# A change to a kernel

A Trainium2 kernel in raw Bass. Each change is traced through the code before it is run; then its result is given, and at the end why.

## The inputs

From the reference program:

~~~python
D_MODEL = 1024
BATCH = 1
SEQ = 256
DEPTH = 2
EPS = 1e-6
D_FF = -(-8 * D_MODEL // (3 * 256)) * 256
POOL_WINDOWS = (2, 4, 8, 16)
POOL_WIDTH = D_MODEL // 2
POOL_GROUP = POOL_WIDTH // len(POOL_WINDOWS)
HGRN_HEADS = 4
HGRN_DK = 128
HGRN_DV = (D_MODEL // 2) // HGRN_HEADS
HGRN_CHUNK = 64
HGRN_KW = HGRN_HEADS * HGRN_DK
HGRN_VW = HGRN_HEADS * HGRN_DV
HYB_IN = POOL_WIDTH + 2 * HGRN_KW + 2 * HGRN_VW
HYB_OUT = POOL_WIDTH + HGRN_VW
DIL_GROUPS = ((128, 1), (512, 4), (2048, 16))
ATT_HEADS_PER_GROUP = 8
ATT_HEAD_DIM = 64
ATT_GROUP_WIDTH = ATT_HEADS_PER_GROUP * ATT_HEAD_DIM
N_ATT_HEADS = len(DIL_GROUPS) * ATT_HEADS_PER_GROUP
ATT_QKV = 3 * len(DIL_GROUPS) * ATT_GROUP_WIDTH
ATT_OUT = ATT_GROUP_WIDTH
REL_BUCKETS = 32
REL_MAX_DIST = 2048
N_HYB = (DEPTH + 1) // 2
N_ATT = DEPTH // 2
D_MIX = D_MODEL
FOX_HEADS = 8
FOX_HEAD_DIM = 64
FOX_WIDTH = FOX_HEADS * FOX_HEAD_DIM
Q_BLOCK = 128
S5_WIDTH = D_MIX - FOX_WIDTH
S5_GROUP = 16
S5_STATE = 64
def setup_inputs(seed=0):
    out = dict(first_inputs(seed))
    for name, value in second_inputs(seed + 1).items():
        if name != "x":
            out[name + "_2"] = value
    return out
def setup_inputs(seed=0):
    import zlib
    import numpy as np
    out = dict(_drawn_inputs(seed))
    spreads = {}
    factors = {'s5_a_re_2': 64.0,
     's5_a_im_2': 33.464,
     's5_log_dt_2': 41.136,
     's5_b_re_2': 40.496,
     's5_b_im_2': 38.424,
     's5_c_re_2': 51.176,
     's5_c_im_2': 43.112,
     's5_b_glu_2': 52.529,
     'mlstm_conv_b_2': 27.375,
     'mlstm_i_bias_2': 36.987,
     'moe_b_group_2': 22.079,
     'moe_b_expert_2': 26.955}
    for name, (base, spread) in spreads.items():
        noise = np.random.default_rng([zlib.crc32(name.encode()), seed]).standard_normal(out[name].shape)
        drawn = base * np.exp(spread * noise) if base else spread * noise
        out[name] = jnp.asarray(drawn.astype(out[name].dtype))
    for name, factor in factors.items():
        out[name] = (out[name] * factor).astype(out[name].dtype)
    return out
~~~

## The kernel

This version passes the check below. Parts that the changes do not touch are left out, as marked.

~~~python
import math
from contextlib import ExitStack
import numpy as np
import concourse.bass as bass
from concourse import mybir
ALU = mybir.AluOpType
ACTF = mybir.ActivationFunctionType
F32 = mybir.dt.float32
F32R = mybir.dt.float32r
I32 = mybir.dt.int32
AX = mybir.AxisListType
P = 128
S = 256
D = 1024
NEG = -1.0e30
NF = 11
NRAW = 4
NSPLIT = 5
LOOK = 3
# ... lines 20 to 39 left out
    out, at = {}, 0
# ... lines 41 to 48 left out
def weight_plan():
# ... lines 50 to 55 left out
        for at, count in ranges:
# ... lines 57 to 70 left out
    for l in range(2):
# ... lines 72 to 90 left out
        first["ffn", l] = len(out)
        pairs([("ffn_w_in", (l,), i * 256) for i in range(NF)],
              [("ffn_w_in", (l,), 2816 + i * 256) for i in range(NF)],
              [("ffn_w_out", (l,), i * 256) for i in range(NF)])
# ... lines 95 to 114 left out
PLAN, FIRST = weight_plan()
# ... lines 116 to 121 left out
MLS_AT = {
    0: (("q", 1, 0), ("q", 1, 1)), 1: (("k", 1, 0), ("k", 1, 1)), 2: (("v", 1, 0), ("v", 1, 1)),
    3: (("q", 2, 0), ("q", 2, 1)), 4: (("k", 2, 0), ("k", 2, 1)), 5: (("v", 2, 0),), 6: (("v", 2, 1),),
    7: (("q", 3, 0), ("q", 3, 1)), 8: (("k", 3, 0), ("k", 3, 1)), 9: (("o", 1, 0),), 10: (("o", 1, 1),),
# ... lines 126 to 131 stand in the diff
ADA_BEHIND_LEVELS = (32, 33, 34, 35)
def ada_plan():
    step, total, end = {}, {}, {}
    at = 1
# ... lines 136 to 145 stand in the diff
        last = pieces[7]
        if part == 2 and p != 3:
            last = max(last, FIRST[STAGES[n]] + ROWS_LOADED + 8)
# ... lines 149 to 151 left out
        at = last + (4 if p < 5 else 5)
    return step, total, end
ADA_STEP, ADA_TOTAL, ADA_END = ada_plan()
# ... lines 155 to 158 left out
def ada_places():
    piece = {x: n for n, xs in ADA_STEP.items() for x in xs}
    piece.update((x, 22) for x in ADA_BEHIND_LEVELS)
    place, count, before, load = [], [], [], {}
    times, last = {}, {}
    for x in range(96):
# ... lines 165 to 176 left out
        times[i] = times.get(i, 0) + 1
        place.append(i)
        count.append(times[i])
        before.append(last.get(i))
        if x >= 20:
            early = piece[x] - (9 if 24 <= x < 28 else 3 if 28 <= x < 32 else 8 if 32 <= x < 40 else 6)
            if 22 <= i < 28:
                early = max(early, FIRST["ffn", 0])
# ... lines 185 to 189 left out
    place, count, before = [], [], []
# ... lines 191 to 207 left out
        self.sem, self.n = sem, 0
class Own:
    def __init__(self, e, sig):
        self.e, self.sig, self.last = e, sig, None
    def __call__(self, ins, sig=None):
        sig = sig or self.sig
# ... lines 214 to 217 left out
    def frees(self, ins, u):
        sem, n = u.free
        ins.then_inc(sem, 1)
        self.last = (sem, n)
        return self.last
    def wait(self, at=None):
        sem, n = at or self.last
        self.e.wait_ge(sem, n)
class Use:
    def __init__(self, b, fill, free, before, piece):
        self.b, self.fill, self.free, self.before, self.piece = b, fill, free, before, piece
class Ring:
    def __init__(self, base, fill, free):
        self.base, self.fill, self.free = base, fill, free
        size = len(fill)
        self.i, self.filled, self.freed, self.prior, self.uses = 0, [0] * size, [0] * size, [None] * size, {}
    def take(self, tag, piece, k=1, fill=None, free=None):
# ... lines 235 to 237 left out
        before = []
# ... lines 239 to 248 left out
        u = Use(self.base + b, fill, free, before, piece)
# ... lines 250 to 252 left out
        self.uses[tag] = u
        return u
def v3(ap, n):
    return ap.rearrange("p (a b) -> p a b", a=n)
def v4(ap, n, m):
    return ap.rearrange("p (a b c) -> p a b c", a=n, b=m)
# ... lines 259 to 264 left out
        self.t, self.at, self.end = t, at, end
    def take(self, n):
        at = self.at
# ... lines 268 to 270 left out
def build(nc, a, out):
    ctx = ExitStack()
    with ctx:
        def sb(name, cols, dt=F32):
            return ctx.enter_context(nc.sbuf_tensor(name, [P, cols], dt))
# ... lines 276 to 280 left out
                return t
        def sig(name):
            return Sig(ctx.enter_context(nc.semaphore(name)))
# ... lines 284 to 291 stand in the diff
        GL = sb("GL", 2048, F32R)
        ACC = sb("ACC", 1024)
        AD = sb("AD", 2048)
        T1R = rounded("T1R", 2048)
        T1 = sb("T1", 2048)
        T2R = rounded("T2R", 2048)
        T2 = sb("T2", 2048)
        RS = sb("RS", 1024)
        WR = sb("WR", NRAW * 1024)
        WH = sb("WH", NSPLIT * 1024, F32R)
        WL = sb("WL", NSPLIT * 1024, F32R)
        ARR = rounded("ARR", ARENA)
        AR = sb("AR", ARENA)
        MC = sb("MC", 168)
        SM = sb("SM", 800)
        CT = sb("CT", CN)
        PR = sb("PR", PN)
# ... lines 309 to 318 left out
        s_sq, s_t2, s_xl, s_diag, s_mu = (sig(f"s_{n}_made") for n in ("sq", "t2", "xl", "diag", "mu"))
        s_xn, s_v, s_y, s_upd, s_fin = (sig(f"s_{n}_made") for n in ("xn", "v", "y", "upd", "fin"))
        s_gh, s_gl = sig("s_gh_made"), sig("s_gl_made")
        ring = Ring(0, [sig(f"s_bank{i}_filled").sem for i in range(4)], [sig(f"s_bank{i}_free").sem for i in range(4)])
# ... lines 323 to 329 left out
            return PR[0:p, at + a0:at + a0 + n]
        def cst(name, a0=0, n=None, p=P):
            at, w = CO[name]
# ... lines 333 to 339 stand in the diff
        post_row = (T1[:, 1536:2048], T2[:, 1536:2048])
        ln_g, ln_b = AD[:, 0:1024], AD[:, 1024:2048]
        csil, csil_d = SM[:, 8:16], SM[:, 0:8]
        st_post, st_pre, st_ln = (MC[:, 96 + 24 * i:120 + 24 * i] for i in range(3))
        def bank(b, lo=0, hi=512, p=P, p0=0):
            t = PSA if b < 4 else PSB
            o = (b % 4) * 512
# ... lines 347 to 352 stand in the diff
            return ident[0:k, i:i + 1].to_broadcast([k, P])
        def raw_slot(n):
            x = RAW_PLACE[n]
# ... lines 356 to 361 left out
        def used(n):
            stage = sum(1 for x in ends if x <= n)
            if n + 1 in ends:
                return s_y.sem, 4 * (stage + 1)
            return s_used.sem, n + 1 - stage
        GLB, at = {}, 0
        for name, n in (("hyb", 3), (("ffn", 0), NF), ("att", 2), (("ffn", 1), NF), ("fox", 4), (("moe", 0), NTURN),
# ... lines 369 to 371 left out
        STAGE = {n: i for i, n in enumerate(FIRST)}
        SPLIT = {n: i for i, n in enumerate(x for x in FIRST if x[0] != "moe")}
# ... lines 374 to 382 left out
        poolw = v3(T2[:, 0:512], 4)
# ... lines 384 to 391 left out
        tmps = {j: [v3(AR[:, x + 512 * i:x + 512 * i + 512], 2) for i in range(2)] for j, x in tmp_at.items()}
# ... lines 393 to 397 left out
        apts = [T2[:, 768:1536], r.take(768)]
        aSb = [T1[:, 0:768], T1[:, 768:1536], T2[:, 0:768]]
# ... lines 400 to 414 left out
        Br, Bi, sGr, sGi = (v3(x, 4) for x in (T1[:, 0:1024], T1[:, 1024:2048], T2[:, 0:1024], T2[:, 1024:2048]))
        sHr, Nn = v3(RS[:, :], 4), v3(ACC[:, :], 4)
        fq_at, fk_at = (tuple(v3(x[:, 1024 * y:1024 * y + 1024], 4) for y in range(2)) for x in (GHF, GLF))
# ... lines 418 to 433 left out
        r = Region(AR, r.at, 15376)
        epick = [r.take(256) for _ in range(2)]
        upper = r.take(128)
# ... lines 437 to 442 stand in the diff
            return SM[:, sm_at[0] - n:sm_at[0]]
        rl = v3(SM[:, 600:640], 2)
        r_m1, r_g4, r_ex, r_sm, r_ow, r_gv = (small(2), v3(small(8), 2), v3(small(8), 2), small(2), v3(small(16), 2),
                                              small(2))
        r_oh, r_o1 = r_ow[:, :, 0:4], r_ow[:, :, 4:8]
        r_order, r_mg = small(4), small(2)
        r_sel, r_es = v4(small(32), 2, 4), v3(small(8), 2)
        r_e1, r_o2, r_l2 = small(2), v3(small(8), 2), v3(small(8), 2)
        r_e2, r_p2, r_w1, r_w2 = small(2), small(2), small(2), small(2)
        sm_at[0] = 64
        r_c, r_zero, r_end, r_base, r_le = (small(4) for _ in range(5))
        r_qq, r_q, r_a, r_tf = v3(small(8), 2), small(2), small(1), small(NJOB)
        etab = [small(8) for _ in range(2)]
        eshare_at = sm_at[0]
        eshare = v4(small(32), 2, 4)
        ecount = [eshare[:, 0, 0, :]] + [small(4) for _ in range(NJOB - 2)] + [eshare[:, 1, 3, :]]
        r_tile, r_job = small(NJOB).bitcast(I32), small(NJOB).bitcast(I32)
# ... lines 460 to 463 left out
        s_csil, s_dif, s_lev, s_sqh = (sig(f"s_{n}_made") for n in ("csil", "dif", "level", "sqh"))
        s_rh, s_yh, s_e0, s_gates = (sig(f"s_{n}_made") for n in ("rh", "yh", "e0", "gates"))
        s_ahyb, s_brows = sig("s_hyb_act"), sig("s_brow_made")
        s_neg, s_exp, s_val, s_td = (sig(f"s_{n}_made") for n in ("neg", "exp", "val", "td"))
        s_s5a, s_s5d, s_s5b, s_s5p = sig("s_s5_act"), sig("s_s5_dve"), sig("s_s5_blk"), sig("s_s5_pool")
        s_trig, s_ang, s_grot, s_ys = (sig(f"s_{n}_made") for n in ("trig", "ang", "grot", "ys"))
        s_rows = sig("s_headrows_made")
        s_lsa, s_lsd, s_cpos = sig("s_logsig_act"), sig("s_logsig_dve"), sig("s_cpos_made")
# ... lines 472 to 477 stand in the diff
        s_eol = sig("s_eout_low_made")
        s_heads = sig("s_heads_turned")
        s_ta, s_lg, s_upa = (sig(f"s_{n}_made") for n in ("first_t2", "logits", "first_upd"))
        s_oh, s_gam, s_pick, s_xhj, s_xlj = (sig(f"s_{n}_made") for n in ("onehot", "groups", "pick", "xhj", "xlj"))
        s_sil, s_acc, s_eout, s_xp = (sig(f"s_{n}_made") for n in ("sil", "acc", "eout", "xp"))
        s_mix, s_share, s_ecount = (sig(f"s_{n}_made") for n in ("mix", "share", "ecount"))
# ... lines 484 to 489 left out
        def _(e):
            taken = [0]
            def mm(o, l, r, start, stop, skip=False):
                return e.matmul(o, l, r, start=start, stop=stop, skip_group_check=skip)
# ... lines 494 to 497 left out
            def use(tag, k=1, of=ring, fill=None, free=None):
                u = of.take(tag, taken[0] - 1, k, fill, free)
                for sem, n in u.before:
                    e.wait_ge(sem, n)
                return u
# ... lines 503 to 508 left out
            def ada_total(p):
                n, part = ADA_PARTS[p]
                acc = accs[p == 1]
                u = use(("ada", p), 2 if part == 2 else 1, of=ada_ring(p))
# ... lines 513 to 520 left out
            def piece():
                n = taken[0]
                if n in ADA_TOTAL:
                    ada_total(ADA_TOTAL[n])
                taken[0] += 1
                e.wait_ge(s_lo.sem, n + 1)
                return n, hi_slot(n), lo_slot(n)
            def half_of_features(u, half, stage):
                n, h, l = piece()
                h, l = v3(h, 4), v3(l, 4)
                for f in range(2):
                    for k in range(4):
                        kk = 4 * half + k
                        if n - FIRST[stage] < 2 and f == 0:
                            e.wait_ge(s_xl.sem, 8 * SPLIT[stage] + kk + 1)
                        t = mm3(bank(u.b, f * 256, f * 256 + 256), h[:, k, f * P:(f + 1) * P],
                                l[:, k, f * P:(f + 1) * P], xh[:, kk, :], xl[:, kk, :],
                                half == f == k == 0, kk == 7)
                t.then_inc(used(n)[0], 1)
            def features(tag, stage, free=None):
                u = use(tag, fill=used(taken[0] + 1), free=free)
# ... lines 542 to 547 stand in the diff
                u.piece = n
                h, l = v3(h, 8), v3(l, 8)
                for k in range(8):
                    if n == FIRST[stage]:
                        e.wait_ge(s_xl.sem, 8 * SPLIT[stage] + k + 1)
                    t = mm3(bank(u.b, 0, 256), h[:, k, :], l[:, k, :], xh[:, k, :], xl[:, k, :], k == 0, k == 7)
                t.then_inc(used(n)[0], 1)
            def half_of_tokens(u, half):
                n, h, l = piece()
                h, l = v3(h, 4), v3(l, 4)
                for m in range(2):
                    for k in range(4):
                        kk = 4 * half + k
                        sl = slice(m * P, (m + 1) * P)
                        t = mm3(bank(u.b, m * 256, m * 256 + 256), xh[:, kk, sl], xl[:, kk, sl], h[:, k, :],
                                l[:, k, :], half == m == k == 0, kk == 7)
                t.then_inc(used(n)[0], 1)
            def tokens(tag):
                u = use(tag, fill=used(taken[0] + 1))
                u.piece = taken[0] + 1
                half_of_tokens(u, 0)
                half_of_tokens(u, 1)
            def down(i, made, first, last, bank_of=lambda b: 4 + b):
                n, h, l = piece()
# ... lines 572 to 597 left out
            def into_features(stage, src, by, ready, each=1):
                st = STAGE[stage]
                for j in range(8):
                    o = j % each * 256
                    if o == 0:
                        u = use(("tp", st, j), free=(s_t2.sem, 8 * st + j + each))
# ... lines 604 to 610 left out
            def into_features_by_tiles(st, by, ready, between):
                us = [use(("tp", st, j), free=(s_t2.sem, 8 * st + j + 2)) for j in range(0, 8, 2)]
# ... lines 613 to 675 left out
            def turn(i, src, n, made):
                u = use(("pt", i), 1 if n <= 4 else 2, of=pring)
                e.wait_ge(*made)
                for x in range(n):
                    t = e.transpose(bank(u.b + x // 4, (x % 4) * P, (x % 4) * P + P), src[:, x * P:(x + 1) * P], ident)
                t.then_inc(u.fill[0], 1)
            def turn_out(stage, src, tiles):
                us = [use((stage, "tf", f), free=(s_gl.sem, GLB[stage] + f // 2 + 1)) for f in range(0, 4, 2)]
                for m in range(2):
                    e.wait_ge(s_ot.sem, tiles + m + 1)
# ... lines 686 to 749 left out
            u = use("cross")
# ... lines 751 to 754 left out
            u = use("o", 2)
            e.wait_ge(*ring.uses["cross"].free)
            e.wait_ge(*pring.uses["lev", 7, 1].free)
            o = PSA[:, u.b * 512:u.b * 512 + 1024]
# ... lines 759 to 767 left out
            u = use("ss")
# ... lines 769 to 774 left out
            u = use("rb", 2, free=(s_yh.sem, 1))
            e.wait_ge(s_rh.sem, 1)
            for hd in range(4):
                t = mm(PSA[:, u.b * 512 + hd * 256:u.b * 512 + hd * 256 + 256], row_of(hd, 4), T2[0:4, 768:1024],
# ... lines 779 to 782 left out
                down(s, 2, False, False)
            down_by_tiles(range(6, 8), [3, 3], True)
            pre(1)
# ... lines 786 to 794 stand in the diff
                            aside(-1)
                            wait_sums_read(STAGE[stage])
                        if i < n - 1:
# ... lines 798 to 802 left out
            def bias_rows(at):
                if at == 4:
                    u = use("brow")
# ... lines 806 to 808 left out
            gated(("ffn", 0), NF, bias_rows)
# ... lines 810 to 815 left out
            def att_scores(i):
                h, qt = divmod(i, 2)
                n = (qt + 1) * P
                if i % 4 == 0:
                    e.wait_ge(*ring.uses["q", h // 2, 2].free)
                    e.wait_ge(*ring.uses["k", h // 2, 2].free)
                u = use(("as", i), 2)
                at = score_at(u, qt)
                for g in (0, 2, 1) if qt else (0, 1, 2):
                    tile, o = g * 4 + h // 2, (h + g // 2) % 2 * 64
                    t = mm(PSA[:, at + g * n:at + g * n + n],
                           aqf[o:o + 64, tile, qt * P:qt * P + P], akf[o:o + 64, tile, 0:n], True, True, skip=True)
                t.then_inc(u.fill[0], 1)
            def att_value(i):
                h, qt = divmod(i, 2)
                n = 3 * (qt + 1)
                if i % 8 == 0:
                    e.wait_ge(*ring.uses["v", i // 8, 2].free)
                e.wait_ge(*pring.uses["pt", i].free)
                for x in range(n):
                    g, kt = divmod(x, qt + 1)
                    c = g * 512 + h * 64
                    o = qt * 256 + h % 4 * 64
                    t = mm(bank(4 + h // 4, o, o + 64), apts[i % 2][:, x * P:(x + 1) * P], avt[:, kt, c:c + 64],
                           x == 0, x == n - 1)
                t.then_inc(s_val.sem, 1)
# ... lines 842 to 845 left out
                att_project("v", 0, g)
            wait_sums_read(STAGE["att"])
            def turn_heads(g):
                if g:
                    e.wait_ge(s_gl.sem, GLB["att"] + 1)
                for m in range(2):
                    e.wait_ge(s_ot.sem, 2 * g + m + 1)
                    for f in range(2):
                        at = m * 512 + (2 * g + f) * P
                        t = e.transpose(bank(4, f * 256 + m * P, f * 256 + m * P + P), aot[:, at:at + P], ident)
                t.then_inc(s_heads.sem, 1)
            def att_sums(b):
                return ring.uses["adown", b].b
            early = []
            def early_rows(m, x):
                if not early:
                    early.extend(piece() for _ in range(2))
                    e.wait_ge(s_gl.sem, GLB["att"] + 1)
                if x == 0:
                    for b in (2 * m, 2 * m + 1):
                        use(("adown", b), fill=(s_y.sem, 4 * STAGE["att"] + b + 1), free=(s_xn.sem, 8 + b + 1))
                n, h, l = early[x]
                for half in range(2):
                    fs, ts = slice(half * 512, half * 512 + 512), slice(m * P, m * P + P)
# ... lines 870 to 890 stand in the diff
            down_by_tiles(range(2, 4), [GLB["att"] + 2] * 2, True, att_sums)
            pre(3)
            def s5_blocks(at):
                for k, (where, src) in enumerate(((15, lambda r, i: blk[:, r * 512 + i * P:r * 512 + i * P + P]),
                                                  (27, lambda r, i: v4(blk, 2, 4)[:, r, i, :]))):
                    if at == where:
                        e.wait_ge(s_s5b.sem, 1 + k)
                        for r in range(2):
                            u = use(("s5t", k, r))
# ... lines 900 to 902 left out
            gated(("ffn", 1), NF, s5_blocks)
            into_features_by_tiles(STAGE["fox"], None, [(s_xn.sem, 14), (s_xn.sem, 16)], 9)
            u = use("fgate")
            e.wait_ge(s_foxg.sem, 16)
            for k in range(8):
                e.wait_ge(s_t2.sem, 8 * STAGE["fox"] + k + 1)
                t = mm(bank(u.b, 0, 256, p=8), foxg[:, k, :], t2[:, k, :], k == 0, k == 7)
            t.then_inc(u.fill[0], 1)
            def s5_in(i):
                for pair in range(2):
                    us = [use(("s5b", i, 2 * pair + x)) for x in range(2)]
# ... lines 914 to 919 left out
            def s5_out(i):
                u = use(("s5y", i))
                e.wait_ge(s_grot.sem, i + 1)
                for x, (r, src) in enumerate(((0, sHr), (0, Nn), (1, sC[i]), (1, sS[i]))):
                    for jj in range(4):
                        t = mm(bank(u.b, 0, 256, p=32, p0=32 * jj), CTt[r][:, i, 32 * jj:32 * jj + 32], src[:, jj, :],
                               x == 0, x == 3, skip=True)
# ... lines 927 to 945 left out
            wait_sums_read(STAGE["fox"])
            e.wait_ge(s_rows.sem, 4)
            def fox_scores(i):
# ... lines 949 to 952 left out
                u = use(("fs", i), free=(s_exp.sem, 16 + i + 1))
                mm(bank(u.b, n - P, n), ident, cst("causal"), True, False, skip=True)
                t = mm(bank(u.b, 0, n), fq_at[h % 2][:, h // 2, qt * P:qt * P + P], fk_at[h % 2][:, h // 2, 0:n],
                       False, True, skip=True)
                t.then_inc(u.fill[0], 1)
            fox_scores(0)
            for i in range(18):
# ... lines 960 to 967 left out
                if 1 <= i <= 16:
                    turn(16 + i - 1, fSb[(i - 1) % 3], (i - 1) % 2 + 1, (s_exp.sem, 16 + i))
# ... lines 970 to 1012 left out
            def gather(l, tile):
                u = use((("moe", l), "in", tile), 2, free=(s_xlj.sem, 4 * l + 2 * tile + 2))
# ... lines 1015 to 1029 left out
            def moe(l):
                stage = ("moe", l)
                def gate_and_up(u, i, part):
# ... lines 1033 to 1044 left out
                    for k in range(2):
                        kk = 2 * part + k
                        t = mm3(bank(u.b), jh[:, kk, :], jl[:, kk, :], h[:, k, :], lo[:, k, :], kk == 0, kk == 7)
                    t.then_inc(used(n)[0], 1)
                def turn_product(i):
                    u = use((stage, "turned", i), free=(s_gl.sem, GLB[stage] + i + 1))
# ... lines 1051 to 1054 left out
                def expert_down(i):
                    j, x = divmod(i, 4)
                    if x == 0:
                        wait_sums_read(STAGE[stage])
                        if j >= 2:
                            e.wait_ge(s_eol.sem, 2 * NJOB * l + 2 * j - 2)
                    for kk in range(2):
# ... lines 1062 to 1070 left out
                        if i < NTURN - 1 or kk == 0:
                            t.then_inc(used(n)[0], 1)
                def open_back(b):
                    use((stage, "back", b), fill=(s_y.sem, 4 * STAGE[stage] + b + 1),
# ... lines 1075 to 1122 left out
            u = use("mgate", free=(s_mg.sem, 2))
            e.wait_ge(s_mlsg.sem, 64)
            for k in range(8):
                e.wait_ge(s_t2.sem, 8 * STAGE["mls"] + k + 1)
# ... lines 1127 to 1170 left out
            wait_sums_read(STAGE["mls"])
            def mls_sums(b):
                return ring.uses["mdown", b].b
            for i in range(18):
                if i < 16:
                    mls_scores(i)
                if i == 16:
                    for b in range(4):
                        use(("mdown", b), fill=(s_y.sem, 4 * STAGE["mls"] + b + 1), free=(s_v.sem, 8 + b + 1))
# ... lines 1180 to 1184 left out
                if 1 <= i <= 16:
                    turn(32 + i - 1, mSb[(i - 1) % 3], (i - 1) % 2 + 1, (s_msb.sem, i))
# ... lines 1187 to 1194 left out
        def _(e):
            A = Own(e, s_act)
            high, known = [0], [0]
            def act(o, i, f, bias=0.0, scale=1.0, accum=None):
                if accum is None:
                    return e.activation(o, i, f, bias=bias, scale=scale)
                return e.activation(o, i, f, bias=bias, scale=scale, accum_out=accum)
            def hi_to(n):
                while high[0] <= min(n, KNOWN[known[0]]):
                    m = high[0]
                    high[0] += 1
                    e.wait_ge(s_raw[RAW_PLACE[m]].sem, 16 * RAW_COUNT[m])
                    if m >= NSPLIT:
                        sem, k = used(m - NSPLIT)
                        e.wait_ge(sem, k)
                    A(e.copy(hi_slot(m), raw_slot(m)), s_hi)
            def filled(u):
                if u.piece >= 0:
                    hi_to(u.piece + LOOK)
                e.wait_ge(*u.fill)
            def stage_done(stage, j):
                hi_to(ends[STAGE[stage]] - 1 + LOOK)
                e.wait_ge(s_y.sem, 4 * STAGE[stage] + j + 1)
# ... lines 1218 to 1269 left out
            def keep_turned(i, n, dst, val):
# ... lines 1271 to 1275 left out
                e.copy(dst[:, 0:n * P], PSB[:, o:o + n * P]).then_inc(u.free[0], 1)
# ... lines 1277 to 1284 left out
            A(act(h_e0, h_e0, ACTF.Exp), s_ahyb)
# ... lines 1286 to 1288 left out
            for s in range(2):
                u = ring.uses["q", s]
                filled(u)
                A.frees(act(Qh[:, s * 512:(s + 1) * 512], bank(u.b), ACTF.Silu), u)
            for s in range(2):
                u = ring.uses["f", s]
                filled(u)
                act(Fh[:, s * 512:(s + 1) * 512], bank(u.b), ACTF.Sigmoid)
                A.frees(act(Kh[:, s * 512:(s + 1) * 512], bank(u.b), ACTF.Sigmoid, scale=-1.0), u)
            for s in range(2):
                u = ring.uses["pp", s]
                filled(u)
                act(YP[:, 2 * s, :], bank(u.b, 0, 256), ACTF.Copy, scale=par("pscale", 2 * s, 1))
                A.frees(act(YP[:, 2 * s + 1, :], bank(u.b, 256, 512), ACTF.Copy, scale=par("pscale", 2 * s + 1, 1)), u)
            A.wait()
            A(e.copy(gh[:, 0:4, :], YP), s_gh)
            for s in range(2):
# ... lines 1306 to 1308 left out
                A.frees(e.copy(hVt[:, :, s * 256:(s + 1) * 256], v3(bank(u.b), 2)), u)
            for s in range(2):
                u = ring.uses["g", s]
                filled(u)
                A.frees(act(Sg[:, s * 512:(s + 1) * 512], bank(u.b), ACTF.Silu), u)
            u = ring.uses["cross"]
            filled(u)
            A.frees(e.copy(A2, v3(bank(u.b), 4)), u)
            u = ring.uses["o"]
            filled(u)
            A(act(T1[:, 0:1024], PSA[:, u.b * 512:u.b * 512 + 1024], ACTF.Square), s_sqh)
            hi_to(ring.uses["rb"].piece + LOOK)
            e.wait_ge(s_yh.sem, 1)
            for x in (4, 6):
                A(e.copy(gh[:, x:x + 2, :], v3(YH, 4)[:, x - 4:x - 2, :]), s_gh)
# ... lines 1324 to 1338 stand in the diff
                A(e.copy(gh[:, 2 * (i % 2):2 * (i % 2) + 2, :], tmps[STAGE[stage]][i % 2]), s_gh)
            for i in range(NF):
                gate(("ffn", 0), i)
                high_of(("ffn", 0), i)
            post(1, ("ffn", 0))
            pre(2)
            def query(p, g):
                u = ring.uses["q", p, g]
                filled(u)
                A.frees(act(aqf[:, g * 4 + p, :], bank(u.b, 0, 256), ACTF.Copy, scale=0.125), u)
            def high_heads(g):
                e.wait_ge(s_heads.sem, g + 1)
                A(e.copy(gh[:, 2 * g:2 * g + 2, :], v3(bank(4), 2)), s_gh)
            for g in range(3):
                query(0, g)
            for i in range(17):
                if i < 16:
                    h, qt = divmod(i, 2)
                    c = 8 * qt + h
                    hi_to(ring.uses["as", i].piece + LOOK)
                    sbf = aSb[i % 3][:, 0:3 * P * (qt + 1)]
                    e.wait_ge(s_neg.sem, i + 1)
                    A(act(sbf, sbf, ACTF.Exp, bias=mx[:, c:c + 1], accum=den[:, c:c + 1]), s_exp)
                for kind, p, g in ATT_BESIDE.get(i, ()):
                    if kind == "q":
                        query(p, g)
# ... lines 1365 to 1373 stand in the diff
            s_dt, s_mag, s_th, s_nn, s_cs, s_sn = s5c[0:6]
            half = cst("half", 0, 1)
            for i in range(NF):
                gate(("ffn", 1), i)
                if i == 0:
                    A(act(s_dt, par("ldt"), ACTF.Exp), s_s5a)
                if i == 3:
                    e.wait_ge(s_s5d.sem, 1)
                    A(act(s_mag, s_mag, ACTF.Exp), s_s5a)
                    e.wait_ge(s_s5d.sem, 2)
                    act(s_sn, s_th, ACTF.Sin)
                    A(act(s_cs, s_th, ACTF.Abs))
                    A.wait()
                    A(act(s_cs, s_cs, ACTF.Sin, scale=-1.0, bias=half), s_s5a)
                for k, where, dst in ((0, 5, BT), (1, 9, CTt)):
                    if i == where:
                        for r in range(2):
# ... lines 1391 to 1393 left out
                            A.frees(e.copy(dst[r], v3(bank(u.b), 4)), u)
                if i >= 7:
                    e.wait_ge(s_ang.sem, i - 6)
                    A(act(sC[i - 7], sS[i - 7], ACTF.Abs))
                    A.wait()
                    act(sS[i - 7], sS[i - 7], ACTF.Sin)
                    A(act(sC[i - 7], sC[i - 7], ACTF.Sin, scale=-1.0, bias=half), s_trig)
                high_of(("ffn", 1), i)
            post(3, ("ffn", 1))
            for x in (GHF, GLF):
                A(act(v3(x[:, :], 16), ident.unsqueeze(1).to_broadcast([P, 16, P]), ACTF.Copy, scale=0.0))
            A.wait()
            for j in range(8):
                keep_features(STAGE["fox"], j, 1.0, 0.0)
            def log_sigmoid(k, x):
                e.wait_ge(s_lsd.sem, k + 1)
                A(act(x, x, ACTF.Exp))
# ... lines 1411 to 1490 left out
            def moe(l):
# ... lines 1492 to 1514 left out
                def keep_sums(j):
                    n = FIRST[stage] + 24 * j + (27 if j < NJOB - 1 else 23)
                    hi_to(n + LOOK)
                    for half in range(2):
                        if half and j < NJOB - 1:
                            e.wait_ge(*used(n))
# ... lines 1521 to 1635 left out
        def _(e):
# ... lines 1637 to 1645 left out
            def tt(o, i, j, op):
                return e.tensor_tensor(o, i, j, op)
# ... lines 1648 to 1663 left out
            def filled(u):
                if u.piece >= 0:
                    lo_to(u.piece + LOOK)
                e.wait_ge(*u.fill)
            def stage_done(stage, j):
                lo_to(ends[STAGE[stage]] - 2 + LOOK)
                e.wait_ge(s_y.sem, 4 * STAGE[stage] + j + 1)
# ... lines 1671 to 1918 left out
            for li, h in enumerate(levels):
# ... lines 1920 to 1938 left out
                for half, u in enumerate(us):
                    dst = Am[:, 4 * half:4 * half + 4, :]
                    if h == 0:
                        V.frees(tt(dst, v3(bank(u.b), 4), rep(ident, 4), ALU.mult), u)
                    else:
                        mask = cst("hm", (li - 1) * P, P).bitcast(I32)
                        V.frees(e.copy_predicated(dst, rep(mask, 4), v3(bank(u.b), 4)), u)
# ... lines 1946 to 1949 left out
            v, y, t = (T2[0:4, 512 + 256 * i:768 + 256 * i] for i in range(3))
            filled(ss)
            V.frees(ts(v, bank(ss.b, 0, 256, p=4), 1e-6, None, ALU.add), ss)
            rsqrt(v, y, t, s_rh)
            e.wait_ge(*ring.uses["g", 1].free)
            V.frees(stt(YH, PSA[:, o.b * 512:o.b * 512 + 1024], par("onorm"), Sg, ALU.mult, ALU.mult), o)
# ... lines 1956 to 1958 left out
            t = tt(YH, YH, PSA[:, u.b * 512:u.b * 512 + 1024], ALU.mult)
            V(t, s_yh)
            for k, x in enumerate((4, 6)):
                low_of(2 + k, x, x + 2, v3(YH, 4)[:, x - 4:x - 2, :])
# ... lines 1963 to 1972 stand in the diff
            for i in range(NF):
                product(("ffn", 0), i)
                low_of_product(("ffn", 0), i)
                if i == 1:
                    u = ring.uses["brow"]
                    filled(u)
                    V.frees(tt(brow, bank(u.b, 0, 384, p=24), aux2[0:24, 384:768], ALU.add), u)
                    V.wait()
                    V(e.tensor_copy(brow[:, 0:1], brow[:, 0:1]), s_brows)
            post(1, ("ffn", 0))
# ... lines 1983 to 1986 left out
            def normalize_out(o_, units):
                for qt in range(2):
                    e.wait_ge(s_exp.sem, units - 1 + qt)
# ... lines 1990 to 1992 left out
                    V(tt(v3(o_[:, qt * 512:(qt + 1) * 512], 8), v3(bank(4 + qt), 8),
                         wide(rd[:, 8 * qt:8 * qt + 8], 64), ALU.mult), s_ot)
            def normalize_heads(g):
                for qt in range(2):
                    at = slice(8 * qt + 4 * g, 8 * qt + 4 * g + 4)
                    e.wait_ge(s_exp.sem, 8 * g + 7 + qt)
# ... lines 1999 to 2001 left out
                    V(tt(v3(aot[:, qt * 512 + g * 256:qt * 512 + g * 256 + 256], 4), v3(bank(4 + g, qt * 256, qt * 256 + 256), 4),
                         wide(rd[:, at], 64), ALU.mult), s_ot)
            def low_heads(g):
                low_of(GLB["att"] + g + 1, 2 * g, 2 * g + 2, v3(bank(4), 2))
# ... lines 2006 to 2010 left out
            def key_or_value(kind, x, g):
                u = ring.uses[kind, x, g]
                filled(u)
                if kind == "k":
                    V.frees(e.tensor_copy(akf[:, g * 4 + x, :], bank(u.b, 0, 256)), u)
                else:
                    c = g * 512 + x * 256
                    V.frees(e.tensor_copy(avt[:, :, c:c + 256], v3(bank(u.b), 2)), u)
# ... lines 2019 to 2022 left out
            for i in range(16):
# ... lines 2024 to 2026 left out
                sbf = aSb[i % 3][:, 0:3 * n]
# ... lines 2028 to 2032 left out
                V.frees(tt(v3(sbf, 3), v3(PSA[:, at:at + 3 * n], 3), bias_of(h, n), ALU.add), u)
                V.wait()
                V(e.tensor_reduce(mx[:, c:c + 1], sbf, AX.X, ALU.max, negate=True), s_neg)
                for kind, x, g in ATT_BESIDE.get(i, ()):
                    if kind != "q":
# ... lines 2038 to 2046 stand in the diff
            pre(3)
            def reduce_angle(x, n):
                c1 = 6.28125
# ... lines 2050 to 2289 left out
                V(ts(r_tile, cst("tt", 0, NJOB), r_a, None, ALU.is_gt))
# ... lines 2291 to 2334 left out
                    V(ts(epick[tile][:, m * P:m * P + P], cst("tt", 0, P), r_q[:, m:m + 1], -float(P * tile),
                         ALU.subtract, ALU.is_equal), s_pick)
# ... lines 2337 to 2475 left out
        def _(e):
            def load_raw(n):
# ... lines 2478 to 2481 left out
                if kind in "mn" and n == FIRST["moe", at[0]] + NRAW:
                    e.wait_ge(s_y.sem, 4 * STAGE["moe", at[0]])
# ... lines 2484 to 2509 left out
            def load_ada(x):
                n, part = ADA_PARTS[x // 8]
                k, i = x % 8, ADA_PLACE[x]
                if ADA_BEFORE[x] in ADA_BY_PE:
                    e.wait_ge(s_xl.sem, 8)
# ... lines 2515 to 2527 left out
            def gate_rows(n):
                e.wait_ge(s_xl.sem, 8 * (n + 1))
# ... lines 2530 to 2556 left out
            e.wait_ge(s_xl.sem, 8)
# ... lines 2558 to 2598 left out
        at, n = CO[name]
# ... lines 2600 to 2643 left out
        at, n = PO[name]
# ... lines 2645 to 2671 left out
    at = AO["relb"][0]
# ... lines 2673 to 2691 left out
~~~

## The check

Each version is built for the chip and then run in the instruction-level simulator with its race detector on. The run must end, and the outputs must be finite and agree with the reference within bounds. A version can fail by a data race, a semaphore race, a deadlock, NaN or inf, wrong values, a read of memory that it has not written, or a refusal by the build. The simulator fills memory that was never written with NaN and refuses most reads of bytes that still belong to an earlier tile.

## Change 1, to the kernel above

~~~diff
--- before.py
+++ after.py
@@ -126,6 +126,7 @@
     11: (("v", 3, 0), ("v", 3, 1)), 12: (("o", 2, 0),), 13: (("o", 2, 1),), 14: (("o", 3, 0),), 15: (("o", 3, 1),),
 }
 MLS_SILUS = {2: 1, 5: 2, 10: 3}
+WIDE_FFN = (("ffn", 0),)
 STAGES = list(FIRST)
 ADA_PARTS = [(0, 1), (0, 0), (1, 1), (0, 2), (1, 0), (2, 1), (2, 0), (1, 2), (3, 1), (3, 0), (2, 2), (3, 2)]
 ROWS_LOADED = 12
@@ -136,10 +137,11 @@
     for p in range(2, 12):
         n, part = ADA_PARTS[p]
         if p == 5:
-            at = FIRST["ffn", 0] + 2
+            at = FIRST["ffn", 0] + 6
         if p == 10:
             at = FIRST["att"] + 2
-        pieces = {3: (12, 12, 13, 13, 16, 17, 17, 18), 4: (22, 22, 22, 22, 23, 24, 25, 26)}.get(p, range(at, at + 8))
+        pieces = {3: (12, 12, 13, 13, 16, 17, 17, 18), 4: (22, 22, 22, 22, 23, 24, 25, 26),
+                  9: (82, 83, 84, 85, 86, 87, 88, 88)}.get(p, range(at, at + 8))
         for k in range(8):
             if 8 * p + k not in ADA_BEHIND_LEVELS:
                 step.setdefault(pieces[k], []).append(8 * p + k)
@@ -284,8 +286,7 @@
         PSA = ctx.enter_context(nc.psum_tensor("PSA", [P, 2048], F32))
         PSB = ctx.enter_context(nc.psum_tensor("PSB", [P, 2048], F32))
         XT = sb("XT", 2048)
-        XH = sb("XH", 2048, F32R)
-        XL = sb("XL", 2048, F32R)
+        XHL = sb("XHL", 4096, F32R)
         GHF = plain("GHF", 2048)
         GH = sb("GH", 2048, F32R)
         GLF = plain("GLF", 2048)
@@ -333,7 +334,8 @@
             n = w - a0 if n is None else n
             return CT[0:p, at + a0:at + a0 + n]
         ident, onesd = cst("ident"), cst("onesd")
-        xh, xl = v3(XH[:, :], 8), v3(XL[:, :], 8)
+        xhl = v4(XHL[:, :], 2, 8)
+        xh, xl = xhl[:, 0], xhl[:, 1]
         gh, gl = v3(GH[:, :], 8), v3(GL[:, :], 8)
         t2 = v3(T2[:, :], 8)
         junk, diag = T2[:, :], v3(T2[:, 1792:2048], 2)
@@ -347,6 +349,8 @@
             return t[p0:p0 + p, o + lo:o + hi]
         def quarter(t, b):
             return t[:, 512 * b:512 * b + 512]
+        def parts_of(u):
+            return tuple(v4(PSA[:, u.b * 512:u.b * 512 + 1024], 2, 2)[:, :, x] for x in range(2))
         def score_at(u, qt):
             return u.b * 512 + (0 if qt else 256)
         def row_of(i, k):
@@ -437,6 +441,7 @@
         emix = [(v3(GH[:, 1024:2048], 8), v3(GL[:, 1024:2048], 8)), (v3(T1R[:, 0:1024], 8), v3(T1R[:, 1024:2048], 8))]
         eouts.append((ARR[:, r.at:r.at + 1024], ARR[:, r.at + 1024:r.at + 2048]))
         eraw = [r.take(1024) for _ in range(NFAR)]
+        up_sum = v3(T2[:, 1024:1536], 2)
         sm_at = [640]
         def small(n):
             sm_at[0] += n
@@ -472,6 +477,7 @@
         s_glua, s_pad, s_conv, s_silu = (sig(f"s_{n}_made") for n in ("glua", "pad", "conv", "silu"))
         s_md, s_msb, s_mg, s_mh = (sig(f"s_{n}_made") for n in ("mdec", "msb", "mg", "mh"))
         s_open = sig("s_gates_open")
+        s_small, s_fsil, s_prod = (sig(f"s_ffn_{n}_made") for n in ("small", "silu", "product"))
         s_rd, s_ra = sig("s_route_dve"), sig("s_route_act")
         s_s5r = sig("s_s5_read")
         s_ot, s_rx, s_glum, s_em = (sig(f"s_{n}_made") for n in ("ot", "route", "glum", "em"))
@@ -542,6 +548,23 @@
                 u.piece = taken[0] + 1
                 half_of_features(u, 0, stage)
                 half_of_features(u, 1, stage)
+            def wide_half(u, half, stage):
+                n, h, l = piece()
+                h, l = v3(h, 4), v3(l, 4)
+                for f in range(2):
+                    large_and_small = v3(bank(u.b + f), 2)
+                    for k in range(4):
+                        kk = 4 * half + k
+                        if n - FIRST[stage] < 2 and f == 0:
+                            e.wait_ge(s_xl.sem, 8 * SPLIT[stage] + kk + 1)
+                        mm(large_and_small, h[:, k, f * P:(f + 1) * P], xhl[:, :, kk, :], half == k == 0, kk == 7, skip=True)
+                        t = mm(large_and_small[:, 1, :], l[:, k, f * P:(f + 1) * P], xh[:, kk, :], False, kk == 7, skip=True)
+                t.then_inc(used(n)[0], 1)
+            def wide_features(tag, stage):
+                u = use(tag, 2, fill=used(taken[0] + 1))
+                u.piece = taken[0] + 1
+                wide_half(u, 0, stage)
+                wide_half(u, 1, stage)
             def column(tag, stage):
                 u = use(tag, fill=used(taken[0]))
                 n, h, l = piece()
@@ -786,9 +809,9 @@
             def gated(stage, n, aside):
                 for i in range(n + 1):
                     if i < n:
-                        features((stage, "g", i), stage)
+                        (wide_features if stage in WIDE_FFN else features)((stage, "g", i), stage)
                         aside(3 * i)
-                        features((stage, "u", i), stage)
+                        (wide_features if stage in WIDE_FFN and i < n - 1 else features)((stage, "u", i), stage)
                         aside(3 * i + 1)
                     if i:
                         if i == 1:
@@ -870,21 +893,21 @@
                     t = mm3(bank(att_sums(2 * m + half)), gh[:, x, ts], gl[:, x, ts], h[:, fs], l[:, fs], x == 0, False)
                 if m:
                     t.then_inc(s_used.sem, 1)
-            for i in range(18):
-                if i < 16:
-                    att_scores(i)
+            for i in range(16):
+                att_scores(i)
                 if i >= 2:
                     att_value(i - 2)
                 for x in ATT_BESIDE.get(i, ()):
                     att_project(*x)
-                if i == 16:
-                    early_rows(0, 0)
-                if 1 <= i <= 16:
+                if i:
                     turn(i - 1, aSb[(i - 1) % 3], 3 * ((i - 1) % 2 + 1), (s_exp.sem, i))
-                if i == 13:
+                if i == 12:
                     turn_heads(0)
-                if i == 16:
-                    early_rows(0, 1)
+            early_rows(0, 0)
+            turn(15, aSb[0], 6, (s_exp.sem, 16))
+            att_value(14)
+            att_value(15)
+            early_rows(0, 1)
             early_rows(1, 0)
             turn_heads(1)
             early_rows(1, 1)
@@ -1324,15 +1347,29 @@
             post(0, "hyb")
             pre(1)
             def gate(stage, i):
-                u = ring.uses[stage, "g", i]
+                u, tmp = ring.uses[stage, "g", i], tmps[STAGE[stage]][i % 2]
                 filled(u)
                 if i >= 2:
                     e.wait_ge(s_gl.sem, GLB[stage] + i - 1)
-                A.frees(act(tmps[STAGE[stage]][i % 2], v3(bank(u.b), 2), ACTF.Silu), u)
+                if stage not in WIDE_FFN:
+                    A.frees(act(tmp, v3(bank(u.b), 2), ACTF.Silu), u)
+                    return
+                A(e.copy(tmp, parts_of(u)[1]), s_small)
+                hi_to(u.piece + LOOK + 1)
+                e.wait_ge(*u.free)
+                A(act(tmp, tmp, ACTF.Silu), s_fsil)
             def high_of(stage, i):
                 u = ring.uses[stage, "u", i]
                 hi_to(u.piece + LOOK)
-                e.wait_ge(*u.free)
+                if stage in WIDE_FFN and i < NF - 1:
+                    e.wait_ge(*u.fill)
+                    if i:
+                        e.wait_ge(s_prod.sem, i)
+                    A(e.copy(up_sum, parts_of(u)[1]), s_small)
+                    hi_to(u.piece + LOOK + 1)
+                    e.wait_ge(s_prod.sem, i + 1)
+                else:
+                    e.wait_ge(*u.free)
                 if i >= 2:
                     sem, n = used(FIRST[stage] + 6 * (i - 2) + 9)
                     e.wait_ge(sem, n)
@@ -1365,9 +1402,8 @@
                 if i:
                     keep_turned(i - 1, 3 * ((i - 1) % 2 + 1), apts[(i - 1) % 2], i - 2)
                 if i == 12:
+                    high_heads(0)
                     hi_to(ends[2] - 1)
-                if i == 14:
-                    high_heads(0)
             high_heads(1)
             post(2, "att")
             pre(3)
@@ -1963,10 +1999,23 @@
             post(0, "hyb")
             pre(1)
             def product(stage, i):
-                u = ring.uses[stage, "u", i]
+                g, u, tmp = ring.uses[stage, "g", i], ring.uses[stage, "u", i], tmps[STAGE[stage]][i % 2]
+                if stage in WIDE_FFN:
+                    filled(g)
+                    e.wait_ge(s_small.sem, 2 * i + 1)
+                    V.frees(tt(tmp, parts_of(g)[0], tmp, ALU.add), g)
                 filled(u)
-                e.wait_ge(*ring.uses[stage, "g", i].free)
-                tmp = tmps[STAGE[stage]][i % 2]
+                if stage in WIDE_FFN and i < NF - 1:
+                    e.wait_ge(s_small.sem, 2 * i + 2)
+                    V.frees(tt(up_sum, parts_of(u)[0], up_sum, ALU.add), u)
+                    e.wait_ge(s_fsil.sem, i + 1)
+                    V.wait()
+                    V(tt(tmp, tmp, up_sum, ALU.mult), s_prod)
+                    return
+                if stage in WIDE_FFN:
+                    e.wait_ge(s_fsil.sem, i + 1)
+                else:
+                    e.wait_ge(*g.free)
                 V.frees(tt(tmp, tmp, v3(bank(u.b), 2), ALU.mult), u)
             def low_of_product(stage, i):
                 low_of(GLB[stage] + i + 1, 2 * (i % 2), 2 * (i % 2) + 2, tmps[STAGE[stage]][i % 2])
@@ -2038,9 +2087,10 @@
                         key_or_value(kind, x, g)
                 if i == 11:
                     normalize_heads(0)
+                if i == 13:
+                    low_heads(0)
                 if i == 14:
                     lo_to(ends[2] - 1)
-                    low_heads(0)
             normalize_heads(1)
             low_heads(1)
             post(2, "att")
~~~

### Trace

1. The hunks, in order.
 - `WIDE_FFN` names the stage `("ffn", 0)`.
 - `ada_plan`: part 5 starts at `FIRST["ffn", 0] + 6`, and part 9 gets explicit pieces ending `88, 88`.
 - `XH` and `XL` become one `XHL` of 4096 columns, with `xh`, `xl` as views.
 - `parts_of(u)` views two PSA banks.
 - `up_sum` is `T2[:, 1024:1536]`.
 - New semaphores: `s_small`, `s_fsil`, `s_prod`.
 - PE: `wide_half` and `wide_features` use two ring banks per tag; `gated` selects them, keeping the last "u" narrow.
 - PE attention: 16 trips, `turn_heads(0)` at 12, and a rewritten tail.
 - ACT: `gate` and `high_of` split; `high_heads(0)` moves to 12.
 - DVE: `product` split; `low_heads(0)` moves to 13.

2. `XHL`: 2048 + 2048 columns become 4096, so there is no growth. `v4(XHL, 2, 8)` is [P,2,8,256], so `xhl[:, 0]` is [P,8,256] as before. `xhl[:, :, kk, :]` is [P,2,256] with a step of 2048 elements along the partition. That is 512 moving columns, the limit the Trainium skill gives for a moving operand, and one bank of output.

3. Are the accumulation bits right? For f=0 and f=1 the outputs are banks `u.b` and `u.b+1`. `half == k == 0` starts each bank once, with a matmul covering all 512 columns. Then `mm(large_and_small[:, 1, :], l, xh, False)` adds to columns 256..511, whose bits that start set. The second half never starts. Matmuls complete in program order, so the sum is h·xh in the first 256 columns and h·xl + l·xh in the rest. The Trainium skill clears a whole bank per `first_mm`; no other group shares these banks. This closes.

4. Does PE read `xhl` too early? The `s_xl` wait runs per kk for the first two pieces at f=0, and the same wait guarded `xh` and `xl` before. f=1 repeats the same kk later.

5. Shapes. `v4(PSA[1024 columns], 2, 2)[:, :, x]` is [P,2,256], axis a being the bank (f) and b large/small. That matches `tmp` and `up_sum`. Each DVE add has one PSUM input; the other is SBUF.

6. Gate at i=0. ACT waits the fill, copies the small part to `tmp`, and `s_small` becomes 1. DVE waits `s_small` ≥ 1, adds the large part, and frees g. ACT waits `u.free`, runs Silu in place, and `s_fsil` becomes 1. ACT's PSUM read ends before DVE's begins, so there is no bank collision; PE can reuse the banks only after DVE's free. Silu reads a DVE write through a semaphore.

7. Up at i=0. ACT waits `u.fill`, copies to `up_sum`, and `s_small` becomes 2. DVE waits 2, adds, and frees u; `V.wait()` waits for that very add, since `frees` sets `last`. `s_fsil` ≥ 1 precedes the multiply, and `s_prod` becomes 1. ACT waits 1, then copies `tmp` to `gh`. At i=5 the values are 11, 12 and 6. Overwriting `up_sum` at i waits `s_prod` ≥ i, so product i-1 has read it. At i=10 there is no up copy: `s_small` reaches 10·2+1 = 21 and DVE waits 2·10+1 = 21. `s_fsil` is 11, and ACT takes `u.free` for the narrow bank. The counts agree, and each semaphore has one incrementing engine.

8. `tmp` reuse: gate(2) waits `s_gl` for low 0 before its copy, so DVE's read is finished. `low_of_product(0)` follows ACT's `gh` copy, itself behind `s_prod`.

9. Who else owns `T2[:, 1024:1536]` in ffn0? `t2` feeds `xh` and `xl`. The first `up_sum` copy follows the fill of u0, and PE reached that after all `s_xl` waits, so DVE's reads of `t2` are over. `post_row` is columns 1536..2047, disjoint. The hyb rows end at column 1280 and were used earlier. The attention `apts` (768..1535) start later. Placement of the ada pieces is left out, so an owner there cannot be excluded.

10. Can the ring deadlock? g0 takes 2,3; u0 0,1; g1 2,3 after g0's free; u1 0,1. `brow` takes bank 2 after g1's free. Later pairs may sit across earlier ones, but a g is freed by DVE without needing its u, and a u without needing later work. The wrap of a two-bank take is left out, though `use("o", 2)` and `("as", i)` already depend on it.

11. Split lookahead. gate(1): g1's last piece is 5, `hi_to(8)` precedes the fill, then `hi_to(9)` needs `used(4)`, done. high_of(1): `hi_to(10)` needs `used(5)`, then `hi_to(11)` needs `used(6)`, done after the fill. gate(2): `hi_to(14)` needs `used(9)`, the end of down 0, which needs product 0's `gh` and `gl`; DVE issues that low before product 2. DVE's `filled(g)` converts ahead before waiting. No cycle shows.

12. ada schedule. If ffn0 starts at 28, the parts end at offsets 13, 25, 37, 49 and 60. Offsets 13 to 49 fall on the second piece of "u" in the six-piece period; 60 is the narrow "u". `setdefault(...).append` takes the doubled 88. Lines 149 to 151, placing the totals, and the ada consumers are left out, so no cycle through them can be formed.

13. Attention at 12. `turn_heads(0)` waits `s_ot` from DVE's trip 11; heads 0 to 3 need values 0 to 7, issued by trip 9. ACT at 12 already waited for `turn(11)`, which precedes `turn_heads(0)` on PE, so putting `high_heads(0)` before `hi_to(ends[2] - 1)` adds no need for later pieces. DVE's `low_heads(0)` at 13 follows ACT's trip 12. Later values go to bank 5; `turn_heads(1)` still waits `s_gl`.

14. Attention tail. `early_rows(0, 0)` needs `low_heads(0)` (DVE 13), the `lo_to` of its pieces and score banks freed by trip 15; none needs `turn(15)`. `turn(15, aSb[0], 6)` has 15%3 = 0 and 3·2 = 6. `keep_turned(15, .., 14)` concerns the buffer last read by value 13, issued at trip 15. `att_value(15)` waits its `pt` free. `turn(15)` may wait for `pt` 14, freed at ACT's trip 15. It closes.

15. Forecast: no fault follows from the printed lines. The riskiest new access is ACT's overwrite of `up_sum`, closed by `e.wait_ge(s_prod.sem, i)` against the earlier product. What remains is a hidden owner of T2 or an ada ordering cycle. A pass is expected.

Verdict before the run: it passes the check (chance of passing: 75 in 100).

### Result

The version failed with a data race.

~~~text
PsumBankConflict: PSUM bank conflict (core 0): DVE READ(PSB) and the earlier PE WRITE(PSB) both use PSUM bank 4, partitions 0-31, and nothing orders them: the earlier instruction is PE instruction #2857 and engine DVE is only synchronized with PE instructions through #2840.
Prior Instruction I-3314 :  PE Matmult out=[dt.float32@PSB_set+256:[[2048, 128], [1, 128]]] in=[dt.float32@CT_set:[[1558, 128], [1, 128]], dt.float32@GHF_set+1152:[[2048, 128], [1, 128]]] start_tensor_calc=True stop_tensor_calc=True is_transpose=True tile_size=(128, 128) tile_position=(0, 0) 
Current Instruction I-13675 : DVE TensorTensor wait:S[s_dve_step]>=151 out=[dt.float32@GHF_set+1536:[[2048, 128], [1, 256]]] in=[dt.float32@PSB_set+256:[[2048, 128], [1, 256]], dt.float32@SM_set+488:[[800, 128], [1, 4], [0, 64]]] op=AluOpType.mult  update:S[s_ot_made]++1
~~~

## Trying a fix

The PE line writes PSB+256 from GHF+1152: the transpose of `turn_heads(0)` with m=0, f=1, in bank 4. The DVE line reads PSB+256, 256 columns, into GHF+1536 and raises `s_ot`: `normalize_heads(0)` with qt=1, also bank 4. For m=0 PE waits only `s_ot` ≥ 1, the qt=0 half, so its write can meet the qt=1 read. At trip 13 `turn(12)` had waited `s_exp` ≥ 13, which needs `s_neg` 13 from DVE's trip 12, behind both halves. The change to `if i == 12:` leaves `turn(11)` and `s_exp` ≥ 12, whose `s_neg` precedes the normalization in DVE's trip 11. PE must await both halves before its first transpose; waiting inside `turn_heads` keeps trip 12. For g=1 the normalization reads bank 5, so no such clash exists. `turn_out` writes ring banks in PSA.

~~~diff
--- before.py
+++ after.py
@@ -872,6 +872,6 @@
                 if g:
                     e.wait_ge(s_gl.sem, GLB["att"] + 1)
+                e.wait_ge(s_ot.sem, 2 * g + 2)
                 for m in range(2):
-                    e.wait_ge(s_ot.sem, 2 * g + m + 1)
                     for f in range(2):
                         at = m * 512 + (2 * g + f) * P
~~~

The wait for `s_ot` ≥ 2 puts every bank 4 transpose of `turn_heads(0)` behind both DVE reads. It brings no new dependency: m=1 already required that count, and DVE reaches it in trip 11 without PE's transposes. `turn_heads(1)` gets the count 4, likewise required before. What remains is a later fault hidden by this stop, in the attention tail or a left-out ada consumer; the tail's waits appear satisfiable, so a pass is likely. Chance of passing: 87 in 100.

The patched version passed the check.

The patched version passed, though it was not run on a chip. The pass bears out that the partial wait was the fault: with both bank 4 reads ordered before the first transpose of `turn_heads(0)`, the conflict is gone. For `turn_heads(1)` it adds more order than needed: m = 0 could start at 3, so its overlap with the second bank 5 normalization is given up. Placing the `turn_out` transposes in PSA guesses at left-out lines. `turn_heads(0)` stays at trip 12.

## Why change 1 failed

The rule is that accesses by two of PE, ACT and DVE to one PSUM bank in one 32-partition quadrant must be ordered, one way or the other, whichever columns each uses. Here both DVE reads must come first, because the transposes overwrite the values that they read. Here one increment of `s_ot` stands for one `qt` part, so a wait for the first part leaves the second read of the same bank open.

The partial wait was in the starting kernel too. What protected it there were its neighbours in front of it at trip 13: `att_value(11)` and the `turn` call, whose own waits reached into a later DVE trip.

On a chip the transpose could meet the unfinished read. The Trainium skill's PSUM page says a PE write at the same time as a VectorE read in one bank and quadrant raises `PSUM_COLLISION`. The overlap depends on timing.

The trace in hindsight. Step 13 went wrong. It says "`turn_heads(0)` waits `s_ot` from DVE's trip 11" and treats that as the whole of `normalize_heads(0)`. The step checked that the values were computed, but not that bank 4 was fully read before PE wrote it.

The printed lines were enough: `bank(4, f * 256 + m * P, ...)` with f = 1, m = 0 is 256 to 383, inside the `qt` = 1 read of 256 to 511, and `2 * g + m + 1` is only 1 there.

Step 15's "no fault follows from the printed lines" falls with it. It ranked `up_sum` as riskiest, while the fault lay in the attention move. The feed-forward counts in steps 6, 7 and 11 agree with the printed code, and the patched version leaves that code unchanged.

To carry over. When a call is moved earlier in a pipelined loop, recompute what the neighbouring waits on that engine guaranteed at the old place and what they guarantee at the new one. Check each partial wait against every access that another engine may still have open on the PSUM bank the call writes.
